# A change to a kernel

A Trainium2 kernel in raw Bass. Each change is traced through the code before it is run; then its result is given, and at the end why.

## The inputs

From the reference program:

~~~python
D_MODEL = 1024
BATCH = 1
SEQ = 512
DEPTH = 2
HEAD_DIM = 64
RET_HEADS = 8
DIL_HEADS = 8
SB_HEADS = D_MODEL // HEAD_DIM
RET_WIDTH = RET_HEADS * HEAD_DIM
DIL_WIDTH = DIL_HEADS * HEAD_DIM
SB_WIDTH = SB_HEADS * HEAD_DIM
HYB_IN = 4 * RET_WIDTH + 3 * DIL_WIDTH
D_FF = 2816
BLOCK = 128
RET_CHUNK = 128
RET_ROPE_THETA = 10000.0
ROPE_THETA = 500000.0
ROPE_DIM = HEAD_DIM // 4
DILATED_PATTERNS = ((128, 1), (512, 4), (2048, 16))
NORM_EPS = 1e-6
GN_EPS = 1e-5
N_EVEN = (DEPTH + 1) // 2
N_ODD = DEPTH // 2
MIX_WIDTH = D_MODEL
POOL_WIDTH = D_MODEL // 2
POOL_WINDOWS = (2, 4, 8, 16)
POOL_GROUPS = len(POOL_WINDOWS)
POOL_GC = POOL_WIDTH // POOL_GROUPS
NSA_HEADS = (MIX_WIDTH - POOL_WIDTH) // HEAD_DIM
KV_GROUPS = 2
HEADS_PER_GROUP = NSA_HEADS // KV_GROUPS
N_BRANCH = 3
CMP_LEN = 32
CMP_STRIDE = 16
SEL_LEN = 64
SEL_TOPN = 16
WINDOW = 512
Q_BLOCK = 128
D_FF_2 = 4 * D_MODEL
ROPE_THETA_2 = 10000.0
EPS = 1e-6
NEG = -1e30
FORCED_SCORE = 1e4
def setup_inputs(seed=0):
    out = dict(first_inputs(seed))
    for name, value in second_inputs(seed + 1).items():
        if name != "x":
            out[name + "_2"] = value
    return out
def setup_inputs(seed=0):
    import zlib
    import numpy as np
    out = dict(_drawn_inputs(seed))
    spreads = {}
    factors = {'ffn1_norm': 3.903,
     'ffn2_norm': 5.185,
     'ret_gn': 6.666,
     'final_norm': 2.67,
     'b_mod_2': 2.736,
     'norm1_2': 6.794,
     'q_norm_2': 8.0,
     'k_norm_2': 8.0}
    for name, (base, spread) in spreads.items():
        noise = np.random.default_rng([zlib.crc32(name.encode()), seed]).standard_normal(out[name].shape)
        drawn = base * np.exp(spread * noise) if base else spread * noise
        out[name] = __import__('jax').numpy.asarray(drawn.astype(out[name].dtype))
    for name, factor in factors.items():
        out[name] = (out[name] * factor).astype(out[name].dtype)
    return out
~~~

## The kernel

This version passes the check below. Parts that the changes do not touch are left out, as marked.

~~~python
from contextlib import ExitStack
import numpy as np
import concourse.bass as bass
from concourse import mybir
P = 128
SEQ = 512
D = 1024
KC = D // P
TB = SEQ // P
HD = 64
DEPTH = 2
D_FF = 2816
D_FF_2 = 4096
RET_W = 512
SLAB = 2048
# ... lines 16 to 30 left out
    at = 0
# ... lines 32 to 48 left out
        self.slab = 0
# ... lines 50 to 52 left out
        self.norm = 0
        self.hnorms = 0
        self.order = range(KC)
        self.fresh = False
        self.pending_split = None
# ... lines 58 to 60 left out
        self.deferred = False
# ... lines 62 to 88 left out
def hybrid_stack_kernel(nc, A, out, stop=None):
    def slab_cols(w, c0, c1):
        return ("cols", w, c0, c1)
    phases = []
# ... lines 93 to 160 left out
        phases = phases[:stop]
# ... lines 162 to 167 left out
    with ExitStack() as ctx:
# ... lines 169 to 178 left out
        xT = sb("xT", [P, KC, SEQ])
        raw = sb("raw", [P, 2, SLAB])
        w_hi = sb("w_hi", [P, 2, SLAB], F32R)
        w_lo = sb("w_lo", [P, 2, SLAB], F32R)
        h_at = place[0]
        h_hi = sb("h_hi", [P, KC, SEQ], F32R)
        h_lo_at = place[0]
        h_lo = sb("h_lo", [P, KC, SEQ], F32R)
# ... lines 187 to 192 left out
        nbuf = sb("nbuf", [P, 2, SEQ])
        rstd = sb("rstd", [P, SEQ])
# ... lines 195 to 198 left out
        mods = sb("mods", [P, DEPTH * 48])
# ... lines 200 to 203 left out
        rcol = sb("rcol", [P, TB])
# ... lines 205 to 209 left out
        hn_r = act[:, 4:6].rearrange("p a t -> p (a t)").rearrange("p (w d) -> p w d", d=HD)
        gn_r = scr[:, 0:2].rearrange("p a t -> p (a t)").rearrange("p (w d) -> p w d", d=HD)
        hn_rk = act[:, 6].rearrange("p (w d) -> p w d", d=HD)
        cm_s = sb("cm_s", [P, 2, 32])
        pool_w = rstd[:, :].rearrange("p (g d) -> p g d", g=4)
        w2 = sb("w2", [P, 2, HD])
        hid = sb("hid", [P, 2, 32])
        k_cmp = sb("k_cmp", [P, 2, 32])
        v_cmp = sb("v_cmp", [P, 2, 4 * HD])
        p_cmp = nbuf[:, :, :].rearrange("p a t -> p (a t)").rearrange("p (i h n) -> p i h n", i=TB, h=8)
        assert place[0] <= 229368, place[0]
        ps = ctx.enter_context(nc.psum_tensor("ps", [P, 8, SEQ], F32))
        mod_rows = nc.dram_tensor("mod_rows", (DEPTH * 6, D), F32, kind="Internal").ap()
        def C(name, lo=0, n=None):
            at, width = CONST_COLS[name]
            return consts[:, at + lo:at + (width if n is None else lo + n)]
        def PR(name, i, n=1):
            at, _ = PARAM_COLS[name]
            return params[:, at + i:at + i + n]
        s = {}
# ... lines 230 to 236 stand in the diff
            "att_y", "sb_z", "sb_abs", "sb_e", "sb_ln", "sb_sp", "sb_msk", "sb_sum",
            "sb_cut", "sb_a", "sb_exp", "sb_o", "sb_y", "pl_sum", "pl_tail", "pl_x", "pl_mm", "gate_t",
            "gate_sig", "cm_w", "cm_kp", "cm_h", "cm_act", "cm_o", "cm_k", "kd_copy", "cb_s", "cb_sm",
            "cb_sub", "cb_exp", "cb_t", "cb_pt", "cb_mix", "cb_o", "cb_w", "cb_y", "nh_mm", "nh_t", "nh_v", "oq_hi", "oq_lo", "oq_mm", "oq_x", "mod_silu", "mod_mul", "mod_add", "mod_red",
            "mod_row", "mod_col", "mod_bias", "gmod_one", "gmod_done", "stored", "dve_chain", "act_chain",
# ... lines 242 to 252 left out
        def split_hi(eng, i, e):
            eng.wait_ge(w_loaded[e % 2], i * 16 + (32 - 16 * (e % 2)))
            if not isinstance(i, int) or i >= 2:
                eng.wait_ge(s["slab_used"], i - 1)
            eng.copy(w_hi[:, e % 2], raw[:, e % 2]).then_inc(s["w_hi_done"], 1)
        def split_lo(eng, i, e):
            eng.wait_ge(s["w_hi_done"], i + 1)
            eng.tensor_tensor(w_lo[:, e % 2], raw[:, e % 2], w_hi[:, e % 2].bitcast(F32),
                              ALU.subtract).then_inc(s["w_lo_done"], 1)
        def part_hi(eng, i, part, parts):
            if part == 0:
                eng.wait_ge(w_loaded[i % 2], i * 16 + (32 - 16 * (i % 2)))
                eng.wait_ge(s["slab_used"], i - 1)
            cols = slice(part * SLAB // parts, (part + 1) * SLAB // parts)
            ins = eng.copy(w_hi[:, i % 2, cols], raw[:, i % 2, cols])
            if part == parts - 1:
                ins.then_inc(s["w_hi_done"], 1)
        def part_lo(eng, i, part, parts):
            if part == 0:
                eng.wait_ge(s["w_hi_done"], i + 1)
            cols = slice(part * SLAB // parts, (part + 1) * SLAB // parts)
            ins = eng.tensor_tensor(w_lo[:, i % 2, cols], raw[:, i % 2, cols], w_hi[:, i % 2, cols].bitcast(F32), ALU.subtract)
            if part == parts - 1:
                ins.then_inc(s["w_lo_done"], 1)
        def step_range(c, n, last):
            return n if not last else max(n - 2, 0)
        def run_steps(eng, c, n, last, step):
            full = n if not last else max(n - 2, 0)
            first_then_pairs(eng, 0, full, lambda j, e: step(j, e, True))
            for j in range(full, n):
                step(j, j, False)
        def update_order(c):
# ... lines 285 to 301 stand in the diff
            for _ in range(n):
                pe.matmul(ps[:, bank], h_hi[:, 7, 0:P], h_hi[:, 7], start=True, stop=True)
        def keep_warm_by_weights(pe, c, n):
# ... lines 305 to 316 stand in the diff
                pe.wait_ge(s["consts_loaded"], 16)
            pe.wait_ge(s["norm_chain"], 6 * c.norm)
            for b in range(TB):
                mm = pe.matmul(ps[:, 1, b * P:(b + 1) * P], rcol[:, b:b + 1].to_broadcast([P, P]), C("ident"),
                               start=True, stop=True)
            mm.then_inc(s["bcast_done"], 1)
# ... lines 323 to 332 stand in the diff
            c.slab += 1
            c.proj += 1
        def pe_proj(pe, c, n, kind):
            if n == 0:
                return
# ... lines 338 to 343 left out
            def step(j, e):
# ... lines 345 to 348 left out
                bank = 4 + 2 * ((q0 + e) % 2)
                if kind == "G":
                    wbuf, hbuf = (w_hi, w_lo), (h_hi, h_lo)
                    for k in range(KC):
                        for m, (a, b) in enumerate(THREE):
                            mm = pe.matmul(ps[0:24, bank], wbuf[a][:, (s0 + e) % 2, k * 256:k * 256 + 24], hbuf[b][:, k],
                                           start=(k == 0 and m == 0), stop=(k == KC - 1 and m == 2))
                    mm.then_inc(s["slab_used"], 1)
                    return
                if kind == "T":
                    proj_piece_T(pe, s0 + e, bank, 0, False)
# ... lines 360 to 362 left out
                wbuf, hbuf = (w_hi, w_lo), (h_hi, h_lo)
# ... lines 364 to 373 left out
                mm.then_inc(s["slab_used"], 1)
# ... lines 375 to 382 left out
        def dense_T(pe, c, n):
            for _ in range(n):
# ... lines 385 to 387 left out
                bank = 4 + 2 * (c.proj % 2)
                wbuf, hbuf = (w_hi, w_lo), (h_hi, h_lo)
                for piece in range(2):
                    for k in range(KC):
                        at = k * 256 + piece * P
                        for m, (a, b) in enumerate(THREE):
                            mm = pe.matmul(ps[:, bank + piece], wbuf[a][:, c.slab % 2, at:at + P], hbuf[b][:, k],
                                           start=(k == 0 and m == 0), stop=(k == KC - 1 and m == 2))
                            if piece == 1 and k == KC - 1 and m == 2:
                                mm.then_inc(s["slab_used"], 1)
# ... lines 398 to 400 left out
        def pe_next_half(pe, c):
            wbuf, hbuf = (w_hi, w_lo), (h_hi, h_lo)
            for j, kind in enumerate("TTVVTT"):
                pe.wait_ge(s["w_lo_done"], c.slab + 1)
                e = c.slab % 2
                for part in range(2):
                    p = 2 * j + part
                    bank = 6 + p % 2
# ... lines 409 to 415 left out
                    for t in (0,) if kind == "T" else (2 * part, 2 * part + 1):
                        for k in range(KC):
                            for m, (a, b) in enumerate(THREE):
                                first, final = k == 0 and m == 0, k == KC - 1 and m == 2
# ... lines 420 to 427 left out
                                if ticks == 48:
                                    mm.then_inc(s["slab_used" if part else "nh_mm"], 1)
# ... lines 430 to 435 left out
        def pe_out_half(pe, c, banks=(2, 3)):
            nb = len(banks)
            wbuf, hbuf = (w_hi, w_lo), (h_hi, h_lo)
            for d in range(KC):
# ... lines 440 to 445 left out
                for k in range(4):
                    at = k * SEQ + (d % 4) * P
                    for m, (a, b) in enumerate(THREE):
                        mm = pe.matmul(ps[:, banks[d % nb]], wbuf[a][:, c.slab % 2, at:at + P], hbuf[b][:, 4 + k],
                                       start=(k == 0 and m == 0), stop=(k == 3 and m == 2))
                        if k == 3 and m == 2:
                            mm.then_inc(s["slab_used" if d % 4 == 3 else "oq_mm"], 1)
# ... lines 453 to 458 left out
        def pe_outp(pe, c, n, after="act"):
            s0, r0 = c.slab, c.outp
            wbuf, abuf = (w_hi, w_lo), (a_hi, a_lo)
# ... lines 462 to 502 left out
            mm.then_inc(s["slab_used"], 1)
            def step(j, e):
# ... lines 505 to 508 left out
                mm.then_inc(s["slab_used"], 1)
            first_then_pairs(pe, 1, n - 1, step)
            begin(n - 1)
            for d in update_order(c):
                products(n - 1, 0, d, False, False)
                mm = products(n - 1, 1, d, False, True)
                mm.then_inc(s["slab_used" if d == update_order(c)[-1] else "bank_done"], 1)
# ... lines 516 to 519 left out
        def beside_proj(eng, c, n, last, step_work, split, a_split=None):
# ... lines 521 to 537 left out
        def a_split_hi(eng, c, j, e, ahead=0):
            if not isinstance(j, int) or j >= 2:
                eng.wait_ge(s["slab_used"], j + (c.slab - 1))
# ... lines 541 to 543 left out
            eng.copy(a_hi[:, (c.outp + e) % 2].rearrange("p (a t) -> p a t", a=2), src).then_inc(s["a_hi_done"], 1)
        def a_split_lo(eng, c, j, e, ahead=0):
# ... lines 546 to 551 left out
        def beside_outp(eng, c, n, last, split, a_split, begun):
# ... lines 553 to 563 left out
            def step(j, e, more, ahead):
                eng.wait_ge(s["slab_used"], j + (s0 + 1))
# ... lines 566 to 569 left out
            full = n - 2
# ... lines 571 to 576 left out
        def pe_rope(pe, c, xs, rot):
            for i, (x, o) in enumerate(xs):
# ... lines 579 to 581 left out
                pe.matmul(o, C(rot), x, start=True, stop=True).then_inc(s["rope_rot"], 1)
            c.rope += len(xs)
        def dve_rope(eng, c, xs, cos, sin, tmp):
            for i, (x, o) in enumerate(xs):
# ... lines 586 to 590 left out
                eng.tensor_tensor(xc, x, C(cos, 0, width), ALU.mult).then_inc(s["rope_cos"], 1)
                eng.wait_ge(s["rope_rot"], n + 1)
                eng.tensor_tensor(xs_, o, C(sin, 0, width), ALU.mult).then_inc(s["rope_sin"], 1)
                eng.wait_ge(s["rope_cos"], n + 1)
# ... lines 595 to 611 left out
        def dve_hn_factor(eng, c, m, w, col, upto=None, eps=EPS):
# ... lines 613 to 634 left out
        def qk_rows(h):
            return slice((h % 2) * HD, (h % 2) * HD + HD)
# ... lines 637 to 652 left out
        def pe_attention(pe, c, spec, pool=None):
# ... lines 654 to 656 left out
            for i in range(-1, n + 1):
# ... lines 658 to 683 left out
                if i >= 1:
# ... lines 685 to 689 left out
                    for o in range(2):
                        mm = pe.matmul(ps[qk_rows(o), o_bank(ag), I * P:], spec["v"](br, 2 * hp + o, I),
                                       pT[o][:, 4 * I * P:(3 * I + 4) * P], start=(I == 3), stop=(I == 0),
                                       skip_group_check=True)
# ... lines 694 to 706 left out
        def act_attention(eng, c, spec, hook):
            n = 4 * len(spec["pairs"])
            parts = spec["parts"]
            eng.preload_act_table_set("exp_and_others")
            for i in range(-1, n + 1):
# ... lines 712 to 732 left out
                if i >= 0 and i % 4 == 3:
                    ag = c.attg + i // 4
                    eng.wait_ge(s["att_r"], ag + 1)
                    eng.copy(nbuf[:, ag % 2], ps[:, r_bank(ag)]).then_inc(s["att_rc"], 1)
# ... lines 737 to 746 left out
        def dve_attention(eng, c, spec, hook, gain):
            n = 4 * len(spec["pairs"])
            n_mm = c.oq // 4 * 3
            for i in range(n + 2):
# ... lines 751 to 791 left out
                for d in range(KC):
                    if half_unit(spec, d) != i - 1:
                        continue
                    if d % 4 == 3:
                        eng.wait_ge(s["slab_used"], c.slab + d // 4 + 1)
# ... lines 797 to 809 left out
        def link(eng, ins, also=None):
# ... lines 811 to 817 left out
        def _(sp):
# ... lines 819 to 822 left out
            def load(n, fill):
                s0 = c.slab
                lo = min(max(0, 2 - s0), n)
                for j in range(lo):
                    load_slab(sp, s0 + j, s0 + j, lambda dst: fill(dst, j))
                    if s0 + j == 0:
                        sp.dma_start(xT[:, :, :], A["xT"]).then_inc(s["in_loaded"], 16)
                    elif s0 + j == 1:
                        sp.dma_start(consts[:, :], A["consts"]).then_inc(s["consts_loaded"], 16)
# ... lines 832 to 834 left out
            for pi, ph in enumerate(phases):
# ... lines 836 to 881 left out
                elif ph[0] == "rope" and not decays_asked:
                    decays_asked = True
                    sp.wait_ge(s["x_ready"], KC * sum(q[0] == "outp" for q in phases[:pi]))
                    sp.dma_start(scr[:, 0:8], A["decays"].rearrange("h p t -> p h t")).then_inc(s["dec_loaded"], 16)
                elif ph[0] == "nsa_pre" and ph[2] == 0:
                    l = ph[1]
                    before = phases[:pi]
                    sp.wait_ge(s["x_ready"], KC * sum(q[0] == "outp" or q[2:] == ("final",) for q in before))
                    for g in range(2):
                        rows_g = slice(g * HD, g * HD + HD)
                        sp.dma_start(scr[rows_g, 4:12].rearrange("p a t -> p (a t)").rearrange("p (b l o) -> p b l o", b=2, l=CMP_LEN),
                                     A["cmp_w1_2"][l].rearrange("b (l d) o -> d b l o", d=HD)).then_inc(s["cm_w"], 16)
                        sp.dma_start(w2[rows_g], A["cmp_w2_2"][l].rearrange("b d o -> d b o")).then_inc(s["cm_w"], 16)
                    sp.wait_ge(s["h_lo_done"], KC * sum(q[0] == "norm" and q[2] != "final" for q in before))
                    sp.dma_start(pool_w, A["pool_w_2"][l].rearrange("g c d -> c g d")).then_inc(s["cm_w"], 16)
            sp.wait_ge(s["x_ready"], KC * sum(ph[0] == "outp" or ph[2:] == ("final",) for ph in phases))
            sp.dma_start(out, xT[:, :, :]).then_inc(s["stored"], 16)
# ... lines 899 to 923 left out
        def slab_rope(c, j):
            bank = 4 + 2 * ((c.proj - 1) % 2)
            return [(act[:, 8 + j + 4 * a], ps[:, bank + a]) for a in range(2)]
        def last_turn(c):
            bank = 4 + 2 * ((c.proj - 1) % 2)
# ... lines 929 to 982 left out
        def beside_projection(eng, c, ph, last, split, mine, name, next_ph=None, only=None):
            for i in range(len(ph[2])) if only is None else [only]:
                eng.wait_ge(s["slab_used"], c.slab + 1)
                bank = 4 + 2 * (c.proj % 2)
# ... lines 987 to 990 left out
                if ph[0] == "projG":
                    if mine == 0:
                        eng.copy(gates_T, ps[0:24, bank]).then_inc(s[name], 1)
# ... lines 994 to 996 left out
                elif not c.deferred:
                    dst, src = evac_projection(ph, i, bank, mine)
                    (eng.copy if mine == 0 else eng.tensor_copy)(dst, src).then_inc(s[name], 1)
                elif ph[0] in ("projT", "retention") and mine == 1:
                    eng.wait_ge(s["rstd_done"], c.norm)
                    for piece in range(2):
                        dst, src = evac_projection(ph, i, bank, piece)
                        scale = ph[4] if ph[0] == "projT" and ph[4] is not None and i < 2 else 1.0
                        ins = eng.scalar_tensor_tensor(dst, src, scale, rstd[:, :], ALU.mult, ALU.mult)
                    ins.then_inc(s[name], 1)
                elif ph[0] == "projV" and mine == 0:
                    eng.wait_ge(s["rstd_done"], c.norm)
                    for b in range(TB):
                        dst, src = evac_projection(ph, i, bank, b // 2)
# ... lines 1011 to 1022 left out
        def _(pe):
            c = Cursor()
            pe.wait_ge(s["in_loaded"], 32)
            for ph in phases:
                if ph[0] == "norm":
                    c.norm += 1
                    c.hnorms += ph[2] != "final"
# ... lines 1030 to 1040 stand in the diff
                elif ph[0] == "proj":
                    pe_proj(pe, c, len(ph[2]), "T")
                elif ph[0] == "projT":
                    pe_proj(pe, c, len(ph[2]) - c.begun, "T")
                    c.begun = 0
# ... lines 1046 to 1088 left out
                elif ph[0] == "group_norm":
                    step = ph[1]
                    if step == 0:
                        pe.wait_ge(s["ret_copy"], 4)
                        for g in (0, 1):
                            pe.matmul(ps[:, g], C("bones"), act[:, g], start=True, stop=True).then_inc(s["ret_mean"], 1)
                    elif step == 1:
                        pe_hn_sum(pe, c, [nbuf[:, 0], nbuf[:, 1]], 0)
                        pe.wait_ge(s["ret_cen"], 2)
                        for g in (2, 3):
                            pe.matmul(ps[:, g - 2], C("bones"), act[:, g], start=True, stop=True).then_inc(s["ret_mean"], 1)
# ... lines 1100 to 1113 left out
                elif ph[0] == "stick":
# ... lines 1115 to 1125 left out
                    def sb_z(v):
# ... lines 1127 to 1138 left out
                        for o in range(2):
                            pe.matmul(sb_bank(u, o)[:, 0:SEQ - J * P], act[qk_rows(o), k_at + pair, J * P:(J + 1) * P],
                                      act[qk_rows(o), q_at + pair, J * P:], start=True, stop=True).then_inc(s["sb_z"], 1)
                    def sb_a(v):
# ... lines 1143 to 1148 left out
                        for o in range(2):
                            mm = pe.matmul(sb_bank(u, o)[:, 0:W], C("neg_tri"), sb_sp(u, o), start=False, stop=(J == 3),
                                           skip_group_check=True)
# ... lines 1152 to 1232 left out
                elif ph[0] == "nsa_pre":
# ... lines 1234 to 1274 left out
                    elif step == 4:
# ... lines 1276 to 1280 left out
                        pe_hn_sum(pe, c, [nbuf[:, 0], nbuf[:, 1]], 0)
# ... lines 1282 to 1292 left out
        def _(eng):
# ... lines 1294 to 1297 left out
            eng.activation(c_act[:, :], PR("c", 0, KC), ACT.Silu).then_inc(s["mod_silu"], 1)
            c.pending_split = lambda: split_hi(eng, 1, 1)
            for pi, ph in enumerate(phases):
                last = pi == last_slabs
                if ph[0] == "norm":
                    n = c.norm
                    c.deferred = ph[2] is None
                    for i, k in enumerate(c.order):
                        if c.outs:
# ... lines 1307 to 1322 stand in the diff
                        for i, k in enumerate(c.order):
                            eng.wait_ge(s["h_full"], KC * (c.hnorms - 6) + i + 1)
                            at = ph[2][0] * 48 + ph[2][1] * KC + k
                            eng.activation(h_hi[:, k], nbuf[:, i % 2], ACT.Identity, bias=mods[:, at:at + 1]
                                           ).then_inc(s["h_hi_done"], 1)
                    c.norm += 1
                    c.hnorms += ph[2] != "final"
                    if ph[2] == "final":
                        c.outs += 1
                        c.order = range(KC)
                elif ph[0] == "proj":
                    def work(j, e, bank, split):
                        q = c.proj + e
                        eng.wait_ge(s["slab_used"], j + (c.slab + 1))
# ... lines 1337 to 1342 left out
                        else:
                            eng.wait_ge(s["evac_dve"], j + (c.proj - 1))
                            eng.activation(stage[:, q % 2].rearrange("p (a t) -> p a t", a=2), ps[:, bank:bank + 2],
                                           ACT.Relu).then_inc(s["evac_act"], 1)
                    n = len(ph[2])
                    c.relus = c.proj - c.swiglus
                    beside_proj(eng, c, n, last, work, split_hi, a_split_hi)
# ... lines 1350 to 1355 stand in the diff
                    c.outs += 1
                    if c.pending_split and phases[pi + 1:] and phases[pi + 1][0] == "proj":
                        c.pending_split()
                        c.pending_split = None
                elif ph[0] in ("projT", "projV", "projG"):
# ... lines 1361 to 1365 left out
                elif ph[0] == "group_norm":
# ... lines 1367 to 1371 left out
                    if step in (0, 1):
                        if step == 1:
                            eng.wait_ge(s["hn_sum"], 1)
                        for i in range(2):
                            g = 2 * step + i
                            eng.wait_ge(s["ret_cen"], g + 1)
                            eng.activation(nbuf[:, i], act[:, g], ACT.Square).then_inc(s["hn_sq"], 1)
                elif ph[0] == "dilated":
                    wait_projections(eng, c)
                    c.base = 16
                    def hook(i):
                        if 2 <= i < 6:
                            eng.wait_ge(s["ret_y"], i - 1)
                            eng.copy(h_hi[:, 2 + i], act[:, i - 2]).then_inc(s["oq_hi"], 1)
# ... lines 1386 to 1389 left out
                elif ph[0] == "stick":
# ... lines 1391 to 1396 left out
                    def sb_logs(v):
# ... lines 1398 to 1402 left out
                        if half and J == 3 and v == 4:
                            eng.wait_ge(s["slab_used"], s0)
# ... lines 1405 to 1424 left out
                    for v in range(16):
# ... lines 1426 to 1428 left out
                        if half == 0:
                            for p in nh_ended(v):
                                if 4 <= p < 8:
                                    if p == 4:
                                        eng.wait_ge(s["gmod_done"], DEPTH)
                                    if p % 2:
                                        eng.wait_ge(s["slab_used"], s0 + p // 2 + 1)
# ... lines 1436 to 1444 left out
                        else:
                            if v == 1:
                                eng.wait_ge(s["slab_used"], s0)
                                split_hi(eng, s0 + 1, s0 + 1)
                            if v in (2, 3):
                                for g in (2 * v - 4, 2 * v - 3):
                                    eng.copy(h_hi[:, 4 + g], act[:, g]).then_inc(s["oq_hi"], 1)
# ... lines 1452 to 1463 left out
                elif ph[0] == "nsa":
                    l = ph[1]
                    wait_projections(eng, c)
                    for half in range(2):
                        eng.wait_ge(s["cb_sub"], 2 * l + half + 1)
                        p = p_cmp[:, 2 * half:2 * half + 2, :, 0:N_CMP]
                        eng.activation(p, p, ACT.Exp, scale=HD ** -0.5).then_inc(s["cb_exp"], 1)
                    beside_projection(eng, c, ph[3], last, split_hi, 0, "evac_act")
                    for g in range(2):
                        eng.wait_ge(s["cb_t"], 2 * l + g + 1)
                        eng.copy(scr[:, 4 + g], ps[:, 2 + g]).then_inc(s["cb_pt"], 1)
                    for j in range(2):
                        eng.wait_ge(s["cb_mix"], 4 * l + 3 + j)
                        eng.copy(act[:, 6 + j], ps[:, 6 + j]).then_inc(s["cb_y"], 1)
                    c.base = 4
                    def hook(i):
                        if 4 <= i < 8:
                            g = i - 4
                            eng.wait_ge(s["pl_mm"], 4 * l + g + 1)
                            eng.mul(h_hi[:, 4 + g], ps[:, 2 + g % 2], PR("pool_scale", 4 * l + g)).then_inc(s["oq_hi"], 1)
# ... lines 1484 to 1487 left out
                elif ph[0] == "nsa_pre":
                    l, step = ph[1:]
                    def squares(chunk):
                        eng.wait_ge(s["evac_act"], c.proj)
                        eng.wait_ge(s["evac_dve"], c.proj)
                        for i in range(2):
                            eng.activation(nbuf[:, i], act[:, chunk + i], ACT.Square).then_inc(s["hn_sq"], 1)
                    if step == 0:
                        squares(17)
                    elif step == 1:
# ... lines 1498 to 1503 left out
                        eng.activation(gates[:, :, :], ps[:, 1, 0:TB * 24].rearrange("p (b n) -> p b n", b=TB), ACT.Sigmoid).then_inc(s["gate_sig"], 1)
                    elif step == 2:
# ... lines 1506 to 1508 left out
                        eng.copy(k_compressed, ps[:, 2, 64:64 + N_CMP]).then_inc(s["cm_k"], 1)
                        eng.activation(k_cmp[:, 1, 0:N_CMP], ps[:, 2, 64:64 + N_CMP], ACT.Square).then_inc(s["hn_sq"], 1)
# ... lines 1511 to 1521 left out
                    elif step == 6:
                        eng.wait_ge(s["rope_done"], 16 + 7 * (l + 1))
                        for g in range(2):
                            eng.copy(k_cmp[(1 - g) * HD:(2 - g) * HD, 1, 0:N_CMP],
                                     k_cmp[g * HD:(g + 1) * HD, 0, 0:N_CMP]).then_inc(s["kd_copy"], 1)
        @block.gpsimd
        def _(eng):
# ... lines 1529 to 1573 left out
            eng.wait_ge(s["consts_loaded"], 16)
# ... lines 1575 to 1604 left out
        def _(eng):
# ... lines 1606 to 1608 left out
            c.pending_split = lambda: split_lo(eng, 1, 1)
            def scale(g, bank):
                dve_hn_scale(eng, c, act[:, g], ps[:, bank], PR("ret_gn", g))
# ... lines 1612 to 1614 left out
            for pi, ph in enumerate(phases):
                last = pi == last_slabs
                if ph[0] == "norm":
                    n = c.norm
                    c.deferred = ph[2] is None
                    if c.deferred:
                        def low(i, k):
                            eng.wait_ge(s["h_hi_done"], KC * c.hnorms + i + 1)
                            eng.scalar_tensor_tensor(h_lo[:, k], xT[:, k], PR("norms", ph[1] * KC + k),
                                                     h_hi[:, k].bitcast(F32), ALU.mult, ALU.subtract
                                                     ).then_inc(s["h_lo_done"], 1)
                        for i, k in enumerate(c.order):
                            if c.pending:
                                c.pending(i)
                            if i:
                                low(i - 1, c.order[i - 1])
                        low(KC - 1, c.order[KC - 1])
                    elif c.pending:
                        for i in range(KC):
                            c.pending(i)
# ... lines 1635 to 1645 stand in the diff
                    link(eng, eng.tensor_tensor(u, ms, y, ALU.mult), "norm_chain")
                    link(eng, eng.tensor_tensor(u, u, y, ALU.mult), "norm_chain")
                    link(eng, eng.tensor_scalar(u, u, -0.5, 1.5, ALU.mult, ALU.add), "norm_chain")
                    link(eng, eng.tensor_tensor(rcol[:, :], y, u, ALU.mult), "norm_chain")
                    if ph[2] == "final":
                        eng.wait_ge(s["rstd_done"], n + 1)
                        for k in range(KC):
                            eng.scalar_tensor_tensor(xT[:, k], xT[:, k], PR("norms", ph[1] * KC + k), rstd[:, :],
                                                     ALU.mult, ALU.mult).then_inc(s["x_ready"], 1)
                        c.outs += 1
                        c.order = range(KC)
# ... lines 1657 to 1662 stand in the diff
                            k = c.order[i]
                            if i >= 2:
                                eng.wait_ge(s["h_lo_done"], KC * m + i - 1)
                            eng.scalar_tensor_tensor(nbuf[:, i % 2], xT[:, k], gmod[:, l, part // 3, k:k + 1], rstd[:, :],
                                                     ALU.mult, ALU.mult).then_inc(s["h_full"], 1)
                        def low(i):
                            k = c.order[i]
                            at = l * 48 + part * KC + k
                            eng.wait_ge(s["h_hi_done"], KC * m + i + 1)
                            eng.scalar_tensor_tensor(h_lo[:, k], nbuf[:, i % 2], mods[:, at:at + 1],
                                                     h_hi[:, k].bitcast(F32), ALU.add, ALU.subtract
                                                     ).then_inc(s["h_lo_done"], 1)
                        full(0)
                        for i in range(KC):
# ... lines 1677 to 1682 stand in the diff
                    def work(j, e, bank, split):
                        q = c.proj + e
                        st = stage[:, q % 2]
                        if ph[1] == "swiglu":
                            eng.wait_ge(s["slab_used"], j + (c.slab + 1))
                            eng.tensor_tensor(st[:, 0:SEQ], ps[:, bank], rstd[:, :], ALU.mult).then_inc(s["gate_normed"], 1)
                            eng.tensor_tensor(st[:, SEQ:], ps[:, bank + 1], rstd[:, :], ALU.mult).then_inc(s["up_normed"], 1)
# ... lines 1690 to 1704 left out
                    if c.deferred:
                        eng.wait_ge(s["rstd_done"], c.norm)
# ... lines 1707 to 1709 left out
                elif ph[0] == "outp":
# ... lines 1711 to 1716 left out
                    def update(i, ph=ph, order=c.order, base=base, slabs=c.slab):
# ... lines 1718 to 1725 left out
                        else:
                            eng.wait_ge(s["slab_used"], slabs)
# ... lines 1728 to 1804 left out
                elif ph[0] == "stick":
# ... lines 1806 to 1813 left out
                    def sb_softplus(v):
# ... lines 1815 to 1820 left out
                        for o in range(2):
                            eng.wait_ge(s["sb_sp"], 2 * u + o + 1)
                            diag = sb_sp(u, o)[:, 0:P]
                            eng.tensor_tensor(diag, diag, C("strict"), ALU.mult).then_inc(s["sb_msk"], 1)
# ... lines 1825 to 1835 left out
                    def sb_cut(v):
                        u = u0 + v
                        for o in range(2):
                            eng.wait_ge(s["sb_exp"], 2 * u + o + 1)
                            w = sb_w(u, o, P)
                            eng.tensor_tensor(w, w, C("strict"), ALU.min).then_inc(s["sb_cut"], 1)
# ... lines 1842 to 1844 left out
                    def next_half_T(p):
                        if p % 2:
                            eng.wait_ge(s["slab_used"], (s0 - 6 if half else s0) + p // 2 + 1)
# ... lines 1848 to 1852 left out
                    def out_part(d):
                        if d % 4 == 3:
                            eng.wait_ge(s["slab_used"], s0 + d // 4 + 1)
# ... lines 1856 to 2001 left out
def constants():
    t = np.zeros((P, N_CONST), np.float32)
    def put(name, value):
        at, width = CONST_COLS[name]
# ... lines 2006 to 2043 left out
    end = np.minimum(np.arange(32), N_CMP - 1) * CMP_STRIDE + CMP_LEN - 1
    put("cos_cmp", by_partition(np.cos, 32, 10000.0, end, 1.0))
    put("sin_cmp", by_partition(np.sin, 32, 10000.0, end, 0.0))
    seen = (np.arange(32)[None, None, :] * CMP_STRIDE + CMP_LEN - 1 <= p[:, None, None] + P * np.arange(TB)[None, :, None])
    seen &= np.arange(32)[None, None, :] < N_CMP
    put("mask_cmp", np.where(seen, 0.0, NEG).reshape(P, TB * 32))
    head = 1.0 / np.minimum(np.arange(16)[None, :] + 1, np.array(POOL_WINDOWS)[:, None])
    put("pool_head", np.broadcast_to(head.reshape(1, 64), (P, 64)))
    put("head_cols", (p[:, None] // HD == np.arange(2)[None, :]) / HD)
    return t
def decays():
    h = np.arange(8, dtype=np.float32)
    log_g = np.log((1.0 - 2.0 ** (-5.0 - h)).astype(np.float32)).astype(np.float64)
    dist = np.arange(SEQ)[None, None, :] - np.arange(P)[None, :, None]
    t = np.where(dist >= 0, np.exp(np.maximum(dist, 0) * log_g[:, None, None]), 0.0) * HD ** -0.5
    return np.ascontiguousarray(t.astype(np.float32))
def lay_out(inputs):
    a = {n: np.ascontiguousarray(inputs[n]) for n in WEIGHTS}
    a["xT"] = np.ascontiguousarray(inputs["x"].reshape(SEQ, KC, P).transpose(2, 1, 0))
    cols = []
    def column(v):
        cols.append(np.asarray(v).reshape(-1, P).T)
    for l in range(DEPTH):
        for name in ("ffn1_norm", "mix_norm", "ffn2_norm"):
            column(inputs[name][l])
    column(inputs["final_norm"])
# ... lines 2070 to 2076 stand in the diff
    column(inputs["pool_scale_2"])
    for l in range(DEPTH):
        column(np.tile(inputs["q_norm_2"][l], 2))
    for l in range(DEPTH):
        column(np.tile(inputs["k_norm_2"][l], (1, 2)))
    cols.append(np.tile(inputs["cmp_pe_2"].transpose(3, 0, 1, 2).reshape(HD, -1), (2, 1)))
    a["params"] = np.ascontiguousarray(np.concatenate(cols, axis=1))
# ... lines 2084 to 2088 left out
def kernel(**inputs):
# ... lines 2090 to 2098 left out
    return np.ascontiguousarray(r.results[0]["out_T"].transpose(2, 1, 0)).reshape(1, SEQ, D)
~~~

## The check

Each version is built for the chip and then run in the instruction-level simulator with its race detector on. The run must end, and the outputs must be finite and agree with the reference within bounds. A version can fail by a data race, a semaphore race, a deadlock, NaN or inf, wrong values, a read of memory that it has not written, or a refusal by the build. The simulator fills memory that was never written with NaN and refuses most reads of bytes that still belong to an earlier tile.

## Change 1, to the kernel above

~~~diff
--- before.py
+++ after.py
@@ -230,7 +230,7 @@
         for name in [
             "in_loaded", "consts_loaded", "bank_done", "bcast_done", "gate_normed", "norm_chain", "w_hi_done",
             "w_lo_done", "slab_used", "evac_act", "evac_dve", "a_hi_done", "a_lo_done", "up_normed", "x_ready",
-            "sq_done", "ssq_done", "rms_done", "rstd_done", "h_full", "h_hi_done", "h_lo_done", "rope_cos",
+            "sq_done", "sums_done", "sums_copied", "ssq_done", "rms_done", "rstd_done", "h_full", "h_hi_done", "h_lo_done", "rope_cos",
             "rope_rot", "rope_sin", "rope_done", "hn_sq", "hn_sum", "hn_ms", "hn_rms", "hn_chain", "hn_bcast",
             "hn_done", "dec_loaded", "ret_s", "ret_p", "ret_o", "ret_copy", "ret_mean", "ret_cen", "ret_gate",
             "ret_y", "att_s", "att_max", "att_exp", "att_t", "att_pt", "att_o", "att_rec", "att_r", "att_rc", "att_w",
@@ -285,17 +285,13 @@
             b = 4 + 2 * (c.proj % 2)
             return [0, b, b + 1] + [d for d in range(1, KC) if d not in (b, b + 1)]
         THREE = ((0, 0), (0, 1), (1, 0))
-        def proj_piece_T(pe, e, bank, piece, inc, ks=range(KC), before=None, after=None):
+        def proj_piece_T(pe, e, bank, piece, inc):
             wbuf, hbuf = (w_hi, w_lo), (h_hi, h_lo)
-            for i, k in enumerate(ks):
-                if before:
-                    before(i)
+            for k in range(KC):
                 for n, (a, b) in enumerate(THREE):
                     at = k * 256 + piece * P
                     mm = pe.matmul(ps[:, bank], wbuf[a][:, e % 2, at:at + P], hbuf[b][:, k],
-                                   start=(i == 0 and n == 0), stop=(i == KC - 1 and n == 2))
-                if after:
-                    after(i)
+                                   start=(k == 0 and n == 0), stop=(k == KC - 1 and n == 2))
             if inc:
                 mm.then_inc(s["slab_used"], 1)
         def keep_warm(pe, bank, n=1):
@@ -305,12 +301,18 @@
             pe.wait_ge(s["w_lo_done"], c.slab + 1)
             for _ in range(n):
                 pe.matmul(ps[:, 2], w_hi[:, c.slab % 2, 0:P], w_hi[:, c.slab % 2, 0:SEQ], start=True, stop=True)
-        def pe_stats(pe, c, i):
-            n = c.norm - 1
-            pe.wait_ge(s["sq_done"], KC * n + i + 1)
+        def pe_sums(pe, c, j):
+            pe.wait_ge(s["sq_done"], KC * (c.norm - 1) + (4, 4, 6, 8)[j])
+            for o in range(2):
+                mm = pe.matmul(ps[qk_rows(o), 1], C("ones")[:, 0:HD], act[:, 2 * j + o], start=(j == 0), stop=(j == 3),
+                               skip_group_check=True)
+            if j == 3:
+                mm.then_inc(s["sums_done"], 1)
+        def pe_fold(pe, c):
+            pe.wait_ge(s["sums_copied"], c.norm)
             for b in range(TB):
-                mm = pe.matmul(ps[:, 0, b:b + 1], nbuf[:, i % 2, b * P:(b + 1) * P], PR("col_d", 0),
-                               start=(i == 0 and b == 0), stop=(i == KC - 1 and b == TB - 1), skip_group_check=True)
+                mm = pe.matmul(ps[:, 0, b:b + 1], rstd[:, b * P:(b + 1) * P], PR("col_d", 0),
+                               start=(b == 0), stop=(b == TB - 1), skip_group_check=True)
             mm.then_inc(s["ssq_done"], 1)
         def pe_bcast(pe, c):
             if c.norm == 1:
@@ -323,10 +325,23 @@
         def pe_first_proj(pe, c):
             pe.wait_ge(s["w_lo_done"], c.slab + 1)
             bank = 4 + 2 * (c.proj % 2)
-            stats = (lambda i: pe_stats(pe, c, i)) if c.deferred else None
-            proj_piece_T(pe, c.slab, bank, 0, False, c.order,
-                         lambda i: pe.wait_ge(s["h_lo_done"], KC * (c.hnorms - 1) + i + 1), stats)
-            proj_piece_T(pe, c.slab, bank + 1, 1, True)
+            wbuf, hbuf = (w_hi, w_lo), (h_hi, h_lo)
+            for i, k in enumerate(c.order):
+                pe.wait_ge(s["h_lo_done"], KC * (c.hnorms - 1) + max(i, 1) + 1)
+                for piece in range(2):
+                    at = k * 256 + piece * P
+                    for n, (a, b) in enumerate(THREE):
+                        mm = pe.matmul(ps[:, bank + piece], wbuf[a][:, c.slab % 2, at:at + P], hbuf[b][:, k],
+                                       start=(i == 0 and n == 0), stop=(i == KC - 1 and n == 2))
+                if i == KC - 1:
+                    mm.then_inc(s["slab_used"], 1)
+                if c.deferred and i == 0:
+                    for j in range(3):
+                        pe_sums(pe, c, j)
+                elif c.deferred and i == 2:
+                    pe_sums(pe, c, 3)
+                elif c.deferred and i == 5:
+                    pe_fold(pe, c)
             if c.deferred:
                 pe_bcast(pe, c)
             c.fresh = False
@@ -1030,11 +1045,15 @@
                     c.deferred = ph[2] is None
                     c.fresh = ph[2] != "final"
                     if not c.deferred:
-                        for i in range(KC):
-                            pe_stats(pe, c, i)
-                        keep_warm_by_weights(pe, c, 8)
+                        for j in range(3):
+                            pe_sums(pe, c, j)
+                        keep_warm_by_weights(pe, c, 4)
+                        pe_sums(pe, c, 3)
+                        keep_warm_by_weights(pe, c, 3)
+                        pe_fold(pe, c)
+                        keep_warm_by_weights(pe, c, 9)
                         pe_bcast(pe, c)
-                        keep_warm_by_weights(pe, c, 6)
+                        keep_warm_by_weights(pe, c, 12)
                     if ph[2] == "final":
                         c.outs += 1
                         c.order = range(KC)
@@ -1307,16 +1326,19 @@
                             eng.wait_ge(s["x_ready"], KC * (c.outs - 1) + i + 1)
                         if c.deferred:
                             eng.mul(h_hi[:, k], xT[:, k], PR("norms", ph[1] * KC + k)).then_inc(s["h_hi_done"], 1)
-                        if i >= 2:
-                            eng.wait_ge(s["ssq_done"], KC * n + i - 1)
-                        elif c.hnorms:
-                            eng.wait_ge(s["h_lo_done"], KC * c.hnorms)
-                        eng.activation(nbuf[:, i % 2], xT[:, k], ACT.Square).then_inc(s["sq_done"], 1)
-                    if c.pending_split:
+                        eng.activation(act[:, i], xT[:, k], ACT.Square).then_inc(s["sq_done"], 1)
+                    parts = c.pending_split and not c.deferred and ph[2] != "final"
+                    if c.pending_split and not parts:
                         c.pending_split()
-                        c.pending_split = None
+                    c.pending_split = None
+                    eng.wait_ge(s["sums_done"], n + 1)
+                    eng.copy(rstd[:, :], ps[:, 1]).then_inc(s["sums_copied"], 1)
+                    if parts:
+                        part_hi(eng, c.slab + 1, 0, 2)
                     eng.wait_ge(s["norm_chain"], 6 * n + 1)
                     eng.activation(small[:, 52:56], small[:, 48:52], ACT.Sqrt).then_inc(s["rms_done"], 1)
+                    if parts:
+                        part_hi(eng, c.slab + 1, 1, 2)
                     eng.wait_ge(s["bcast_done"], n + 1)
                     eng.copy(rstd[:, :], ps[:, 1]).then_inc(s["rstd_done"], 1)
                     if ph[2] not in (None, "final"):
@@ -1350,6 +1372,8 @@
                     if ph[1] == "swiglu":
                         c.swiglus += n
                 elif ph[0] == "outp":
+                    if pi + 1 < len(phases) and phases[pi + 1][0] in ("norm", "mods"):
+                        eng.preload_act_table_set("sqrt_and_others")
                     beside_outp(eng, c, ph[3], last, split_hi, a_split_hi, ph[5])
                     c.base = 0
                     c.order = update_order(c)
@@ -1635,11 +1659,12 @@
                     c.pending = None
                     if n == 0:
                         eng.wait_ge(s["consts_loaded"], 16)
-                    if c.pending_split:
+                    parts = c.pending_split and not c.deferred and ph[2] != "final"
+                    if c.pending_split and not parts:
                         c.pending_split()
-                        c.pending_split = None
+                    c.pending_split = None
                     ms, y, u = small[:, 48:52], small[:, 52:56], small[:, 56:60]
-                    eng.wait_ge(s["ssq_done"], KC * (n + 1))
+                    eng.wait_ge(s["ssq_done"], n + 1)
                     link(eng, eng.tensor_scalar(ms, ps[:, 0, 0:TB], EPS, None, ALU.add), "norm_chain")
                     eng.wait_ge(s["rms_done"], n + 1)
                     link(eng, eng.reciprocal(y, y), "norm_chain")
@@ -1657,6 +1682,8 @@
                     elif not c.deferred:
                         m = c.hnorms
                         l, part = ph[2]
+                        if parts:
+                            part_lo(eng, c.slab + 1, 0, 2)
                         eng.wait_ge(s["rstd_done"], n + 1)
                         eng.wait_ge(s["gmod_done"], l + 1)
                         def full(i):
@@ -1677,6 +1704,8 @@
                             if i + 1 < KC:
                                 full(i + 1)
                             low(i)
+                        if parts:
+                            part_lo(eng, c.slab + 1, 1, 2)
                     c.norm += 1
                     c.hnorms += ph[2] != "final"
                 elif ph[0] == "proj":
@@ -2070,7 +2099,7 @@
     for l in range(DEPTH):
         column(inputs["norm1_2"][l])
         column(inputs["norm2_2"][l])
-    cols.append(np.full((P, 1), 1.0 / D, np.float32))
+    cols.append(np.where(np.arange(P)[:, None] % HD == 0, 1.0 / D, 0.0).astype(np.float32))
     column(inputs["ret_gn"])
     column(inputs["c_2"])
     column(inputs["b_mod_2"])
~~~

### Trace

1. The hunks in order.
 - Names: adds `sums_done` and `sums_copied`.
 - `proj_piece_T`: loses `ks`, `before`, `after`.
 - `pe_stats` is replaced by `pe_sums` (reads `C("ones")` and `act[:, 0..7]`, writes bank 1) and `pe_fold` (reads `rstd` and `col_d`, writes bank 0 columns 0..3).
 - `pe_first_proj`: both pieces interleaved over k, banks `bank` and `bank+1`, with sums and fold inside.
 - PE norm: `pe_sums`, `pe_fold`, new warm-up counts.
 - ACT norm: squares go to `act[:, i]`, the `ssq_done` and `h_lo_done` waits are gone, a sums copy goes into `rstd`, and `part_hi` halves appear.
 - ACT outp: table preload.
 - DVE norm: `ssq_done` waits for n+1, and `part_lo` halves appear.
 - `col_d`: 1/D only on partitions 0 and 64.

2. Arithmetic. For j = 0..3, `act[:, 2*j + o]` goes to partitions `qk_rows(o)`. Partitions 0..63 of bank 1 hold the sum of squares 0, 2, 4, 6 and partitions 64..127 that of 1, 3, 5, 7, if "ones" is all ones (its `put` line is left out). The fold multiplies rows 0 and 64 by 1/1024 and adds them, which is the mean of squares. Output [64, 512] fp32 is one bank, and 64 stationary columns give 64 output partitions. The sums are right.

3. Accumulation bits in bank 1. `start=(j == 0)` comes once for o=0 (quadrants 0, 1) and once for o=1 (quadrants 2, 3). By the Trainium skill's PSUM page the clearing covers the bank times the written quadrants, so neither half clears the other. In the fold, `start=(b == 0)` clears bank 0 on all quadrants and columns 1..3 then overwrite on clear bits. Closed.

4. Is bank 1 free when `pe_sums` first writes? `update_order` gives [0, b, b+1, 1, ...], so chunk 1 is at position 3. `(4, 4, 6, 8)[0]` = 4 waits for square 3, whose ACT wait is `x_ready` KC*(c.outs-1)+4, after the update that reads bank 1. With identity order, chunk 1 is at position 1, earlier still. Closed by the value 4.

5. Are banks b and b+1 free in `pe_first_proj`? At i=0 the wait is KC*(hnorms-1)+2, i.e. `low(1)`. In the deferred DVE loop `low(1)` is issued at i=2, after `c.pending(2)`, which takes order[2] = b+1. VectorE is strict FIFO and its next instruction does not start until the pipe empties unless not held; the bank read belongs to `pending(2)`, whose visible completion is `x_ready` and then `h_hi_done` +3. `low(1)` itself waits only for `h_hi_done` +2, so the claim rests on DVE queue order. Bank b+1 is read by an earlier DVE instruction than the one whose increment is awaited. Nothing printed breaks this.

6. Does the deferred path have a cycle? Sums j=3 come after i=2, needing `h_lo_done` +3 and `sq_done` +8. ACT issues all eight mul/square pairs without waiting on PE. Then `c.pending_split()` waits `slab_used` >= (slab+1)-1 = slab, already met by earlier slabs. ACT waits `sums_done` n+1, copies, and the fold after i=5 sees `sums_copied` = c.norm = n+1. DVE waits `ssq_done` n+1: one increment per norm. Then come `norm_chain` 6n+1, `rms_done`, `norm_chain` 6(n+1), the broadcast and `rstd_done`. DVE finishes `low(7)` before waiting on `ssq_done`, so PE is not starved. No cycle.

7. `rstd` reuse. The first copy writes sums after `sums_done`, the fold reads them, and the second copy waits `bcast_done`, which follows the fold on PE. Bank 1 is rewritten by `pe_bcast` only after `norm_chain` 6*c.norm, downstream of the fold, hence of the sums copy. Closed.

8. Halved splits, non-deferred. `part_hi(slab+1, 0, 2)` waits the load and `slab_used` >= slab. `part_lo` waits `w_hi_done` slab+2. ACT's second half is issued before its wait on `bcast_done` and needs only `rms_done` before it, so `w_hi_done` arrives. The warm-up calls wait only `w_lo_done` slab+1, not slab+2. No cycle.

9. `act[:, i]` as square storage. Its allocation and most phase readers are left out. Printed readers such as `h_hi` copies precede the output projection, whose `x_ready` the squares await. At the next norm the squares' own readers are behind earlier PE sums. The removed `nbuf` guards go with the moved destination; `nbuf` is still guarded in the low path by `h_lo_done` at i>=2. Nothing printed contradicts this.

10. Who writes `C("ones")` before its first read? `C` returns a slice of `consts`. Its writer is on SP: for slab 1, `sp.dma_start(consts[:, :], A["consts"]).then_inc(s["consts_loaded"], 16)`, after slab 0, `xT` and slab 1. The old `pe_stats` read `PR("col_d", 0)`, in `params`, not in `consts`. PE's first `consts` read was `C("ident")` in `pe_bcast`, guarded by `if c.norm == 1: pe.wait_ge(s["consts_loaded"], 16)`.

11. The PE stream for the first norm. The block opens with `pe.wait_ge(s["in_loaded"], 32)`; `consts` increments another semaphore. If the norm is deferred, `pe_first_proj` waits `w_lo_done` >= 1 (slab 0) and `h_lo_done` >= 2, then `pe_sums` j=0 waits `sq_done` >= 4 and reads `C("ones")`. If it is not deferred, `pe_sums` comes even earlier. In both cases `pe_bcast` with the `consts_loaded` wait is after all four sums.

12. Could another engine carry the order? `sq_done` comes from ACT squares of `xT`; the visible ACT lines before them wait no `consts_loaded` (four opening lines, 1294 to 1297, are left out). `h_lo_done` comes from DVE `low`, while DVE's `eng.wait_ge(s["consts_loaded"], 16)` at n == 0 stands after all the `low` calls. `w_lo_done` >= 1 covers slab 0 only. The slab 1 split comes after the squares, and even its load would not cover the later DMA: by the Trainium skill's DMA page two DMAs are ordered only through a completion semaphore. The sums' operand is therefore unordered with the DMA that writes it.

13. Other places: `part_lo`, the table preload and the new `col_d` are legal and local. Growth in SBUF is none.

14. Weighing. The one fault found is the first norm's read of `consts` by PE against the `consts` DMA write, with the wait left behind in `pe_bcast`. It is a missing edge on every schedule, so a race detector should name it whether or not the bytes have arrived; if they are late, NaN would follow from the same fault. The remaining doubt is the opening ACT lines, left out. The forecast is a data race.

Verdict before the run: it fails with a data race (chance of passing: 15 in 100).

### Result

The version read memory that it had not written, or went out of bounds.

~~~text
RuntimeError: Attempt to read data for sbuf tensor consts_63 (id: 20) accessed memory that's uninitialized
~~~

## Trying a fix

Steps 10 to 12 found this fault: the uninitialized `consts_63` of the message is likely what `C("ones")` reads in the first norm's `pe_sums`, ahead of the wait in `pe_bcast`. That wait for 16 on `consts_loaded` has to precede the sums.

~~~diff
--- before.py
+++ after.py
@@ -303,4 +303,6 @@
                 pe.matmul(ps[:, 2], w_hi[:, c.slab % 2, 0:P], w_hi[:, c.slab % 2, 0:SEQ], start=True, stop=True)
         def pe_sums(pe, c, j):
+            if c.norm == 1 and j == 0:
+                pe.wait_ge(s["consts_loaded"], 16)
             pe.wait_ge(s["sq_done"], KC * (c.norm - 1) + (4, 4, 6, 8)[j])
             for o in range(2):
@@ -316,6 +318,4 @@
             mm.then_inc(s["ssq_done"], 1)
         def pe_bcast(pe, c):
-            if c.norm == 1:
-                pe.wait_ge(s["consts_loaded"], 16)
             pe.wait_ge(s["norm_chain"], 6 * c.norm)
             for b in range(TB):
~~~

PE now waits for the full count of the `consts` DMA before its first `C("ones")`, and its queue order covers the later `C("ident")` in `pe_bcast`. The DMA is issued beside slab 1, which needs no slab to be freed, so a cycle is unlikely. No count or space changes. The doubt left is a second fault behind the first, in the reuse of `act` or `rstd`, whose readers are partly left out. Chance of passing: 80 in 100.

The patched version passed the check.

The pass confirms that the missing wait was the fault, and it bears on the simulator only, since the patched version was not run on a chip. The patch cures the fault with the order it needs: the sums read `ones` from `consts`, so they could never rightly run beside that load. That removing the later wait is safe rests on PE queue order, as no run tested that hunk alone.

## Why change 1 failed

The deciding rule is from the Trainium skill's DMA page: only the full completion increment says that the data has landed. Before the change, PE's wait in `pe_bcast` came ahead of its first read of `consts`, and `pe_stats` took its operand from `params`. A chip would be exposed too: stale `ones` could give a wrong norm with no error.

The trace in hindsight. Step 14 chose the wrong symptom: "a race detector should name it whether or not the bytes have arrived; if they are late, NaN would follow". That assumed that the race report comes first and that a late load shows as NaN. The stated check lists a read of memory never written as its own failure. The printed SP order puts `consts` behind two slabs and `xT`, while the sums wait for neither slab 1 nor `consts`, so the first read plausibly precedes the write. That pointed to an uninitialized read, though the printed code gives no exact times.

Step 5 holds: the read of bank `b+1` is queued before `low(1)` on an engine that is strict FIFO. The patched version has the same wait on `h_lo_done` and passed the simulator.

To carry over. When a change makes an engine read a once-loaded constant earlier, check that a wait on its load, on that engine or carried to it from another, comes ahead of the new first read. If that load is issued behind others for which the reader does not wait, count a read of unwritten memory among the likely failures, beside a race report.
